# A change to a kernel

A Trainium2 kernel in raw Bass. Each change is traced through the code before it is run; then its result is given, and at the end why.

## The inputs

From the reference program:

~~~python
D_MODEL = 1024
BATCH = 1
SEQ = 256
DEPTH = 2
MOBA_HEADS = 8
HEAD_DIM = 64
MOBA_BLOCK = 256
MOBA_TOPK = 3
MOBA_Q_CHUNK = 16
MLA_HEADS = 8
MLA_Q_LORA = 384
MLA_KV_LORA = 256
MLA_NOPE = 64
MLA_ROPE = 32
MLA_V = 64
ROPE_THETA = 10000.0
DIFF_HEADS = 4
DIFF_QK = 64
DIFF_V = 2 * DIFF_QK
PLE_DIM = 256
Q_BLOCK = 128
NORM_EPS = 1e-5
NEG = -1e30
MOBA_W = MOBA_HEADS * HEAD_DIM
MLA_W = MLA_HEADS * MLA_V
DIFF_W = DIFF_HEADS * DIFF_V
DIFF_QK_W = DIFF_HEADS * 2 * DIFF_QK
IN_SIZES = (MOBA_W, MOBA_W, MOBA_W, MOBA_W,
            MLA_Q_LORA, MLA_KV_LORA, MLA_ROPE, MLA_W,
            DIFF_QK_W, DIFF_QK_W, DIFF_W, DIFF_W)
IN_WIDTH = sum(IN_SIZES)
N_BRANCH = 3
ALPHA = (2 * DEPTH) ** 0.25
BETA = (8 * DEPTH) ** -0.25
D_MIX = D_MODEL
GROUP_DIM = 64
W_A = D_MIX // 4
W_SSD = D_MIX // 2
W_CONF = D_MIX - W_A - W_SSD
A_CONV = 3
SSD_HEAD_DIM = 64
SSD_HEADS = W_SSD // SSD_HEAD_DIM
SSD_GROUPS = 2
SSD_STATE = 128
SSD_CONV = 4
SSD_CHUNK = 128
CONF_KERNEL = 31
def setup_inputs(seed=0):
    out = dict(first_inputs(seed))
    for name, value in second_inputs(seed + 1).items():
        if name != "x":
            out[name + "_2"] = value
    return out
def setup_inputs(seed=0):
    import zlib
    import numpy as np
    out = dict(_drawn_inputs(seed))
    spreads = {}
    factors = {'mla_q_norm_g': 8.0,
     'mla_kv_norm_g': 8.0,
     'diff_lambda': 2.862,
     'diff_subln_g': 8.0,
     'b_merge': 8.0,
     'conf_ln_g_2': 4.339,
     'conf_ln_b_2': 5.741,
     'norm_final_2': 8.107,
     'conv_ssd_b_2': 3.349,
     'ssd_norm_w_2': 3.432,
     'norm_ffn_2': 2.703}
    for name, (base, spread) in spreads.items():
        noise = np.random.default_rng([zlib.crc32(name.encode()), seed]).standard_normal(out[name].shape)
        drawn = base * np.exp(spread * noise) if base else spread * noise
        out[name] = __import__('jax').numpy.asarray(drawn.astype(out[name].dtype))
    for name, factor in factors.items():
        out[name] = (out[name] * factor).astype(out[name].dtype)
    return out
~~~

## The kernel

This version passes the check below. Parts that the changes do not touch are left out, as marked.

~~~python
from contextlib import ExitStack
import numpy as np
import concourse.bass as bass
from concourse import mybir
F32 = mybir.dt.float32
ACT = mybir.ActivationFunctionType
ALU = mybir.AluOpType
AX = mybir.AxisListType
P = 128
S = 256
TT = S // P
D = 1024
DT = D // P
LAYERS = 2
# ... lines 15 to 40 left out
Q_NM, Q_CA, Q_CS, Q_CSB, Q_DS, Q_NW, Q_CC, Q_CCB, Q_CG, Q_CB, Q_NF, Q_NL, Q_BC, P2_END = (
# ... lines 42 to 79 left out
    def at(self, turn, n):
        return turn * self.per + n
# ... lines 82 to 98 left out
    def wait_drained(self, eng, turn, name):
        g = self.index(name)
        s = self.drained[self.owner[g]]
        eng.wait_ge(s.h, s.at(turn, self.nth(g)))
# ... lines 103 to 105 left out
            self.wait_drained(eng, turn, self.names[g - BANKS])
        return g % BANKS
BATCHES = [("moba", 0), ("moba", 1), ("diff", 0), ("diff", 1), ("mla", 0), ("mla", 1)]
ORDER1 = [
# ... lines 110 to 116 stand in the diff
    ("az0", "v"), ("az1", "v"), ("V", 3), ("A", 4), ("bz0", "v"), ("bz1", "v"), ("B", 4),
    ("cz0", "v"), ("cz1", "v"), ("V", 4), ("A", 5), ("dn0", "v"), ("dn1", "v"),
    ("mg0", "a"), ("mg1", "a"), ("B", 5), ("mg2", "a"), ("mg3", "a"), ("V", 5),
] + [(f"ba{j}", "v") for j in range(4)] + [
# ... lines 121 to 124 left out
STEPS = ("A", "B", "V")
UNITS1 = (
# ... lines 127 to 132 left out
    + [x for n, w in enumerate(("w_a", "w_b", "w_c"))
# ... lines 134 to 138 left out
SPLIT1 = ([f"{h}{x}{n}" for h in "ad" for x in "qkv" for n in range(2)] + ["mc0", "mc1"]
          + [f"{z}z{n}" for z in "abc" for n in range(2)] + [f"mg{j}" for j in range(12)])
SPLIT2 = ["gg", "gv", "ac", "ax", "xb0", "xb1", "xb2", "xb3", "ab", "z0", "z1"]
KINDS1 = ["split" if name in ("w_in", "w_merge") and cols == 256 else "plain" for name, _, cols, _ in UNITS1]
assert KINDS1.count("split") == len(SPLIT1) and len(SPLIT1) % 2 == 0
# ... lines 144 to 152 stand in the diff
    return unit.rearrange("p (k t n) -> p t k n", t=2, n=P)[:, t]
def quarter(unit, k):
    return unit[:, k * 512:(k + 2) * 512]
def build_kernel(nc, a, out):
    ctx = ExitStack()
    with ctx:
# ... lines 159 to 164 left out
        def signal(name, per=0):
            return Signal(sem(name), per)
# ... lines 167 to 174 left out
        xT = sb("xT", [P, DT, S])
        m0 = ExitStack()
        xh = sb_r("x_high", [P, DT, S], m0)
        m0.close()
        sq = sb("sq", [P, DT, S])
# ... lines 180 to 202 left out
        peT = sb("peT", [P, 2, S], m1)
# ... lines 204 to 212 left out
        pleT, merged = aqk, dqk
# ... lines 214 to 217 left out
        cat = sb("cat", [P, DT, S], m2)
        rs2 = sb("rs2", [P, 4, S], m2)
        q2 = sb("q2", [P, P2_END], m2)
# ... lines 221 to 233 left out
        gc = sb("gc", [P, 2, S], m3)
        ap_ = sb("ap_", [P, 2, A_TAPS - 1 + S], m3)
        acs_b = sb("ac_sb", [P, 2, S], m3)
        ac_y = sb("ac_y", [P, 2, S], m3)
# ... lines 238 to 240 left out
        dtt = sb("dtt", [P, 8, TT * 8], m3)
        dtb = sb("dtb", [P, TT, 8, P], m3)
        acs = sb("acs", [P, TT, 8], m3)
# ... lines 244 to 247 left out
        yt = sb("yt", [P, 2, S], m3)
# ... lines 249 to 305 left out
        vlink = signal("vector_step", 34)
# ... lines 307 to 312 left out
        def views(b, n=2):
            return bank[b][:, :].rearrange("p (t s) -> p t s", t=n)
# ... lines 315 to 356 left out
        full2 = signal("group2_full", len(ORDER2))
        over_ready = signal("over_list_ready")
        @block.sync
        def _(sp):
# ... lines 361 to 373 left out
            for u, unit in enumerate(units2):
                s, n = slot_freed(kinds2, u) if u >= RING else (w_free, u + 1)
                sp.wait_ge(s.h, s.at(LAYERS, n))
# ... lines 377 to 424 left out
        d2v = signal("drained2_by_vector", sum(o == "v" for _, o in ORDER2))
        G2 = Groups(ORDER2, full2, d2a, d2v)
# ... lines 427 to 429 left out
        z_t = signal("gate_z_tanh", 2)
        dte, dtl, dta = signal("dt_exp", 1), signal("dt_ln", 1), signal("dt_done", 1)
        dtb_r = signal("dt_spread", 1)
# ... lines 433 to 440 stand in the diff
        ff_full, ff_t, ff_g, ff_h, ff_down = (signal(n) for n in (
            "ffn_full", "ffn_tanh", "ffn_gate_done", "ffn_h_ready", "ffn_down_done"))
        g_full, u_full, mo_t, mo_g, mo_h, hT_full, hT_ready = (signal(n, HS) for n in (
# ... lines 444 to 454 left out
        nrm = {n: signal("final_" + n) for n in ("sq", "full", "eps", "std", "rstd", "h")}
        fin_full = signal("result_full")
        @block.tensor
        def _(pe):
            owed = [None]
            def mm(dst, w, x, start, stop, share=False):
                ins = pe.matmul(dst, w, x, start=start, stop=stop, skip_group_check=share)
                if owed[0]:
                    ins.then_inc(owed[0].h, 1)
                    owed[0] = None
                return ins
# ... lines 466 to 497 left out
            def layer_body(layer):
# ... lines 499 to 505 left out
                def take(cols, k):
                    u = turn_to("plain")
                    s = landed[u % RING]
                    pe.wait_ge(s.h, s.at(layer, 16 * (u // RING + 1)))
                    return unit_view(u % RING, cols, k)
# ... lines 511 to 516 left out
                def begin(name):
                    return G1.wait_bank(pe, layer, name)
                def project(name, w, x, k, m=P, wait_x=None):
                    b = begin(name)
                    for t in range(2):
                        for kk in range(k):
                            if wait_x and t == 0 and kk % 2 == 0:
                                wait_x(kk // 2)
                            ins = mm(views(b)[0:m, t, :], w[:, kk, t * m:(t + 1) * m], x[:, kk, :],
                                     kk == 0, kk == k - 1)
                    ins.then_inc(full.h, 1)
# ... lines 528 to 591 left out
                for name, who in ORDER1:
# ... lines 593 to 609 left out
                    elif name == "ms":
                        G1.wait_drained(pe, layer, "mc2")
# ... lines 612 to 628 left out
                    elif name[:2] == "pl":
                        j = int(name[2])
                        if j == 0:
                            w = take(1024, 2)
                            G1.wait_drained(pe, layer, "pt")
# ... lines 634 to 638 left out
                    elif name[:1] == "r":
                        if name == "rk":
                            G1.wait_drained(pe, layer, "mc2")
# ... lines 642 to 681 left out
                    elif name[:2] == "ou":
                        project(name, take(256, 8), merged, 8, wait_x=None if name != "ou0" else (
                            lambda j: pe.wait_ge(mgd.h, mgd.at(layer, 5 + j))))
                    elif name[:2] == "pg":
                        project(name, take(256, 8), r1, 8, wait_x=None if name != "pg0" else (
# ... lines 687 to 696 left out
                    else:
                        split_project(begin(name), *take_split(name), wait_x if name == "aq0" else None)
# ... lines 699 to 712 left out
            def take(cols, k):
                u = turn_to("plain")
                unit_wait(pe, first_units + u)
                return unit_view(u % RING, cols, k)
# ... lines 717 to 723 left out
            def mixer(m):
                def begin(name):
                    return G2.wait_bank(pe, m, name)
                def project(name, w, x, k=DT):
                    b = begin(name)
                    for t in range(2):
                        for kk in range(k):
# ... lines 731 to 736 stand in the diff
                        if wait_x and kk % 2 == 0:
                            wait_x(kk // 2)
                        ins = mm(views(b)[:, t, :], ONES[width], src[:, kk, :], n == 0, n == len(tiles) - 1)
                    return ins
                for name, _ in ORDER2:
                    if name == "ms":
                        begin(name)
                        mean(name, sq, range(DT), wait_x=lambda j: pe.wait_ge(
                            sq_ready.h, sq_ready.at(m, j + 1))).then_inc(full2.h, 1)
                    elif name == "dt":
                        w = take(8, 8)
                        b = begin(name)
                        for t in range(TT):
                            for kk in range(DT):
                                ins = mm(bank[b][:, 8 * t:8 * t + 8], h[:, kk, t * P:(t + 1) * P],
                                         w[:, kk, :], kk == 0, kk == DT - 1)
                        ins.then_inc(full2.h, 1)
                    elif name == "acs":
                        pe.wait_ge(dta.h, dta.at(m, 1))
                        b = begin(name)
# ... lines 757 to 759 left out
                        mm(bank[b][:, 8:16], cst[:, C_TRI:C_TRI + P], x[:, 1, :], False, True).then_inc(
                            full2.h, 1)
                    elif name[:3] == "acb":
# ... lines 763 to 770 left out
                        ins.then_inc(full2.h, 1)
                    elif name[:2] == "xt":
# ... lines 773 to 778 left out
                        ins.then_inc(full2.h, 1)
                    elif name[:2] == "cb":
# ... lines 781 to 783 left out
                        b = begin(name)
                        mm(bank[b][:, 0:S], xc[:, 4 + g, 0:P], xc[:, 6 + g, :], True, True)
                        mm(bank[b][:, S:S + P], xc[:, 4 + g, P:S], xc[:, 6 + g, P:S], True, True).then_inc(full2.h, 1)
                    elif name in ("cm", "cv"):
                        s = cf_sum if name == "cm" else cf_sq
                        pe.wait_ge(s.h, s.at(m, 1))
                        begin(name)
                        mean(name, gc if name == "cm" else sq, (0, 1) if name == "cm" else (4, 5), 0, KV_LORA).then_inc(full2.h, 1)
                    elif name[:2] == "ys":
                        j = int(name[2])
                        if j == 0:
                            G2.wait_drained(pe, m, "xt1")
                        pe.wait_ge(em_r.h, em_r.at(m, 2 * j + 2))
                        b = begin(name)
# ... lines 798 to 801 left out
                        ins.then_inc(full2.h, 1)
                    elif name == "gn":
                        pe.wait_ge(yz_sq.h, yz_sq.at(m, 1))
                        begin(name)
                        mean(name, sq, (0, 1), 0, KV_LORA)
                        mean(name, sq, (2, 3), 1, KV_LORA).then_inc(full2.h, 1)
# ... lines 808 to 816 stand in the diff
                if n < 3:
                    G2.wait_drained(pe, n - 1, [f"wo{j}" for j in range(4) if G2.index(f"wo{j}") % BANKS == 0][0])
                for kk in range(DT):
                    if kk % 2 == 0:
                        pe.wait_ge(nrm["sq"].h, 4 * (n - 1) + kk // 2 + 1)
                    ins = mm(views(0)[:, 0, :], ONES[D], sq[:, kk, :], kk == 0, kk == DT - 1)
# ... lines 823 to 825 left out
            def down(w, x):
                for kk in range(2):
                    for t in range(DT):
# ... lines 829 to 855 left out
            down(take(1024, 2), hf[:, 0]).then_inc(ff_down.h, 1)
# ... lines 857 to 977 left out
        def _(act):
            def fn(dst, src, func, **kw):
                return nc.scalar.activation(dst, src, func, **kw)
# ... lines 981 to 1002 left out
            def layer_body(layer):
                def drain(name, dst, scale=1.0, rows=slice(0, P)):
                    b = G1.wait_full(act, layer, name)
                    copy(dst, views(b)[rows], scale).then_inc(dr_a.h, 1)
# ... lines 1007 to 1026 left out
                def after(name):
                    split1(layer, SPLIT1.index(name) + 2)
                def gate_tanh(names, first):
                    for i, name in enumerate(names):
# ... lines 1031 to 1033 left out
                        fn(tmp[:, i, :], bank[b][:, :], ACT.Tanh, scale=0.5).then_inc(z_tanh.h, 1)
# ... lines 1035 to 1046 left out
                drain("aq0", aqk[:, 0:2, :], scale)
                after("aq0")
                drain("aq1", aqk[:, 2:4, :], scale)
# ... lines 1050 to 1052 left out
                drain("av0", av[:, :, 0:S])
                after("av0")
                drain("av1", av[:, :, S:512])
                after("av1")
                act.wait_ge(lamp.h, lamp.at(layer, 1))
                fn(lam[:, 0:2], lam[:, 0:2], ACT.Exp).then_inc(lame.h, 1)
                exps(0)
                drain("dq0", dqk[:, 0:2, :], scale)
                after("dq0")
                drain("dq1", dqk[:, 2:4, :], scale)
                after("dq1")
                take_turned(0)
                after("dk0")
                after("dk1")
                take_y(0)
                exps(1)
                drain("dv0", dv[:, :, 0:S])
                after("dv0")
                drain("dv1", dv[:, :, S:512])
                after("dv1")
                take_turned(1)
                for i, name in enumerate(("mc0", "mc1")):
                    b = G1.wait_full(act, layer, name)
                    copy(cq[:, 2 * i:2 * i + 2, :], views(b))
                    fn(gates[:, 2 * i:2 * i + 2, :], views(b), ACT.Square).then_inc(dr_a.h, 1)
                take_y(1)
                exps(2)
                b = G1.wait_full(act, layer, "mc2")
# ... lines 1081 to 1091 stand in the diff
                for j in range(4):
# ... lines 1093 to 1100 stand in the diff
                take_turned(3)
                gate_tanh(("az0", "az1"), 0)
                take_y(3)
                act.wait_ge(y_ready.h, y_ready.at(layer, 4))
                fn(gates[:, 0:4, :], y[:, 8:12, :], ACT.Square).then_inc(dn_sq.h, 1)
# ... lines 1106 to 1112 left out
                fn(rstd[:, :, :], rstd[:, :, :], ACT.Sqrt).then_inc(dn_std.h, 1)
# ... lines 1114 to 1120 left out
                after("mg3")
                for j in range(4, 12):
                    merge_gate(j)
                for j in range(4):
                    drain(f"ou{j}", ou[:, 2 * j:2 * j + 2, :], 0.5)
                for j in range(4):
# ... lines 1127 to 1129 left out
                    fn(tmp[:, j % 2, :], bank[b][:, :], ACT.Tanh, scale=0.5).then_inc(dr_a.h, 1)
                    if j >= 2:
                        after(f"mg{8 + j}")
                for j in range(4):
# ... lines 1134 to 1137 left out
                    fn(sq[:, 2 * j:2 * j + 2, :], r1[:, 2 * j:2 * j + 2, :], ACT.Square).then_inc(ln_sq.h, 1)
                G1.wait_drained(act, layer, "lv")
                fn(rstd[:, 0, :], rstd[:, 0, :], ACT.Sqrt).then_inc(ln_std.h, 1)
                for t in range(DT):
                    act.wait_ge(normed.h, normed.at(layer, t + 1))
                    fn(xT[:, t, :], r1[:, t, :], ACT.Identity, bias=par[:, P_LB + t:P_LB + t + 1]).then_inc(
# ... lines 1144 to 1151 left out
            def after(m, name):
                i = m * (len(SPLIT2) + 2 * FD) + SPLIT2.index(name)
                def free(t):
                    if t == 0:
                        act.wait_ge(used.h, first_splits + i + 1)
                    else:
                        G2.wait_full(act, m, name)
                if i + 2 < len(split_at2):
                    split2(i + 2, free)
# ... lines 1161 to 1164 left out
            def mixer(m):
# ... lines 1166 to 1171 left out
                G2.wait_drained(act, m, "ms")
                fn(rs2[:, 0, :], rs2[:, 0, :], ACT.Sqrt).then_inc(std_ready.h, 1)
                high_parts(2 * m)
                b = G2.wait_full(act, m, "gg")
                fn(ta[:, 0], views(b), ACT.Tanh, scale=0.5).then_inc(d2a.h, 1)
                after(m, "gg")
                after(m, "gv")
                b = G2.wait_full(act, m, "ac")
                copy(acs_b[:, :, :], views(b)).then_inc(d2a.h, 1)
                after(m, "ac")
                after(m, "ax")
                act.wait_ge(pad0, 3)
                for j in range(4):
                    b = G2.wait_full(act, m, f"xb{j}")
                    copy(xp[:, 2 * j:2 * j + 2, SSD_TAPS - 1:], views(b)).then_inc(d2a.h, 1)
                    after(m, f"xb{j}")
                after(m, "ab")
# ... lines 1189 to 1194 stand in the diff
                fn(dtt[:, 2, :], dtt[:, 1, :], ACT.Exp).then_inc(dte.h, 1)
                act.wait_ge(dt_w.h, dt_w.at(m, 1))
                fn(dtt[:, 4, :], dtt[:, 3, :], ACT.Ln).then_inc(dtl.h, 1)
                for j in range(2):
                    b = G2.wait_full(act, m, f"z{j}")
# ... lines 1200 to 1221 stand in the diff
            def norm(n):
                for j in range(4):
                    if n < 3:
                        G2.wait_drained(act, n - 1, f"wo{j}")
                    square(j).then_inc(nrm["sq"].h, 1)
                act.wait_ge(nrm["eps"].h, n)
                fn(rs2[:, 0, :], rs2[:, 0, :], ACT.Sqrt).then_inc(nrm["std"].h, 1)
# ... lines 1229 to 1238 left out
            with act.Fori(0, FD // 2) as jj:
                for half in range(2):
                    act.wait_ge(ff_full.h, jj * 4 + (2 * half + 1))
                    fn(ta[:, half], views(2 * half), ACT.Tanh, scale=0.5).then_inc(ff_t.h, 1)
# ... lines 1243 to 1245 left out
            fn(ta[:, 0], views(0), ACT.Tanh, scale=0.5).then_inc(ff_t.h, 1)
# ... lines 1247 to 1251 left out
            fn(lg[:, :, 6, 0:1], lg[:, :, 5, 0:1], ACT.Exp).then_inc(rt_exp.h, 1)
# ... lines 1253 to 1258 left out
            def tanh(turn, s):
                act.wait_ge(g_full.h, turn * HS + s + 1)
                fn(ta[:, 0], views(0), ACT.Tanh, scale=0.5).then_inc(mo_t.h, 1)
# ... lines 1262 to 1316 left out
        def _(dve):
            link_at = [0, 0]
            def tt_(dst, x, z, op):
                return nc.vector.tensor_tensor(dst, x, z, op)
            def ts(dst, x, s1, s2=None, op0=ALU.mult, op1=None):
                if op1 is None:
                    return nc.vector.tensor_scalar(dst, x, s1, None, op0)
                return nc.vector.tensor_scalar(dst, x, s1, s2, op0, op1)
            def stt(dst, x, s1, z, op0, op1):
                return nc.vector.scalar_tensor_tensor(out=dst, in0=x, scalar=s1, in1=z, op0=op0, op1=op1)
            turn = [0]
            def link(ins):
                link_at[0] += 1
                ins.then_inc(vlink.h, 1)
                dve.wait_ge(vlink.h, vlink.at(turn[0], link_at[0]))
            def layer_body(layer):
                turn[0] = layer
                def drain(name, dst):
                    b = G1.wait_full(dve, layer, name)
                    nc.vector.tensor_copy(dst, views(b)).then_inc(dr_v.h, 1)
# ... lines 1337 to 1372 left out
                def x_low(i):
                    dve.wait_ge(xh_ready.h, xh_ready.at(layer, i + 1))
                    pair = slice(2 * i, 2 * i + 2)
                    tt_(xl[:, pair, :], xT[:, pair, :], xh[:, pair, :].bitcast(F32), ALU.subtract).then_inc(
# ... lines 1377 to 1384 left out
                drain("ak0", aqk[:, 4:6, :])
                drain("ak1", aqk[:, 6:8, :])
                dve.wait_ge(par_in.h, par_in.at(layer, par_in.per))
                ts(par2[:, 0:24], par[:, P_BM:P_BM + 24], 0.5).then_inc(halfb.h, 1)
# ... lines 1389 to 1396 left out
                drain("dk0", dqk[:, 4:6, :])
                drain("dk1", dqk[:, 6:8, :])
                softmax(1)
                softmax(2)
                b = G1.wait_full(dve, layer, "ms")
                ts(rstd[:, 0:2, :], views(b), 1e-6, None, ALU.add).then_inc(dr_v.h, 1)
# ... lines 1403 to 1438 left out
                for j in range(2):
                    b = G1.wait_full(dve, layer, f"dn{j}")
                    ts(rstd[:, 2 * j:2 * j + 2, :], views(b), 1e-5, None, ALU.add).then_inc(dr_v.h, 1)
# ... lines 1442 to 1448 left out
                for c, br in enumerate("abc"):
                    for j in range(4):
# ... lines 1451 to 1454 left out
                        if c == 0:
                            stt(dst, g, 1.0, views(b), ALU.add, ALU.mult).then_inc(dr_v.h, 1)
                            continue
                        u = tmp[:, j % 2, :].rearrange("p (t s) -> p t s", t=2)
                        stt(u, g, 1.0, views(b), ALU.add, ALU.mult).then_inc(dr_v.h, 1)
# ... lines 1460 to 1467 left out
                for j in range(4):
# ... lines 1469 to 1471 left out
                    stt(merged[:, 2 * j:2 * j + 2, :], u, 0.5, r1[:, 2 * j:2 * j + 2, :], ALU.mult, ALU.add).then_inc(
                        r2_ready.h, 1)
                b = G1.wait_full(dve, layer, "lm")
                for j in range(4):
                    pair = slice(2 * j, 2 * j + 2)
                    tt_(r1[:, pair, :], merged[:, pair, :], views(b)[:, 0:1, :].broadcast_to([P, 2, S]),
                        ALU.subtract).then_inc((centred if j < 3 else dr_v).h, 1)
                b = G1.wait_full(dve, layer, "lv")
                ts(rstd[:, 0, :], views(b)[:, 0, :], 1e-5, None, ALU.add).then_inc(dr_v.h, 1)
# ... lines 1481 to 1490 left out
            def low_part(k, n):
                dve.wait_ge(hh_ready.h, hh_ready.at(k, n + 1))
                pair = slice(2 * n, 2 * n + 2)
                tt_(hl[:, pair, :], h[:, pair, :], hh[:, pair, :].bitcast(F32), ALU.subtract).then_inc(
                    hl_ready.h, 1)
            def mixer(m):
                def drain(name):
                    return G2.wait_full(dve, m, name)
# ... lines 1499 to 1502 left out
                b = drain("ms")
                ts(rs2[:, 0, :], views(b)[:, 0, :], 1e-5, None, ALU.add).then_inc(d2v.h, 1)
# ... lines 1505 to 1515 left out
                b = drain("gv")
                G2.wait_drained(dve, m, "gg")
                stt(gp[:, :, CONF_TAPS - 1:], ta[:, 0], 1.0, views(b), ALU.add, ALU.mult).then_inc(d2v.h, 1)
                G2.wait_drained(dve, m, "gv")
                def conv(dsts, srcs, cols, bias, k0, k1):
                    for k in range(k0, k1):
                        for dst, src, c, bb in zip(dsts, srcs, cols, bias):
                            x = src[:, k:k + S]
                            if k == 0 and bb is not None:
                                ins = ts(dst, x, q2[:, c:c + 1], q2[:, bb:bb + 1], ALU.mult, ALU.add)
                            elif k == 0:
                                ins = ts(dst, x, q2[:, c:c + 1])
                            else:
                                ins = stt(dst, x, q2[:, c + k:c + k + 1], dst, ALU.mult, ALU.add)
# ... lines 1530 to 1532 left out
                def conf(k0, k1):
                    return conv([gc[:, t, :] for t in range(2)], [gp[:, t, :] for t in range(2)],
                                [Q_CC + CONF_TAPS * t for t in range(2)], [Q_CCB, Q_CCB + 1], k0, k1)
                link(conf(0, 16))
                b = drain("ax")
                G2.wait_drained(dve, m, "ac")
                tt_(ap_[:, :, A_TAPS - 1:], acs_b[:, :, :], views(b), ALU.mult).then_inc(d2v.h, 1)
                G2.wait_drained(dve, m, "ax")
                conv([ac_y[:, t, :] for t in range(2)], [ap_[:, t, :] for t in range(2)],
                     [Q_CA + A_TAPS * t for t in range(2)], [None, None], 0, A_TAPS).then_inc(vlink.h, 1)
                link_at[0] += 1
                conf(16, CONF_TAPS).then_inc(cf_sum.h, 1)
                for j in range(4):
                    G2.wait_drained(dve, m, f"xb{j}")
                    conv([xc[:, t, :] for t in (2 * j, 2 * j + 1)], [xp[:, t, :] for t in (2 * j, 2 * j + 1)],
                         [Q_CS + SSD_TAPS * t for t in (2 * j, 2 * j + 1)],
# ... lines 1549 to 1554 stand in the diff
                    bc[:, 0:8].unsqueeze(1).broadcast_to([P, TT, 8]), ALU.add).then_inc(d2v.h, 1)
                G2.wait_drained(dve, m, "dt")
                stt(dtt[:, 1, :], dtt[:, 0, :], -1.0, dtt[:, 0, :], ALU.mult, ALU.min).then_inc(dt_neg.h, 1)
                dve.wait_ge(dte.h, dte.at(m, 1))
                ts(dtt[:, 3, :], dtt[:, 2, :], 1.0, None, ALU.add).then_inc(dt_w.h, 1)
                silu_x(m, 3)
                dve.wait_ge(dt_w.h, dt_w.at(m, 1))
                link(ts(dtt[:, 5, :], dtt[:, 3, :], 1.0, None, ALU.is_equal))
                dve.wait_ge(dtl.h, dtl.at(m, 1))
                tt_(dtt[:, 4, :], dtt[:, 4, :], dtt[:, 5, :], ALU.add)
                link(stt(dtt[:, 3, :], dtt[:, 3, :], -1.0, dtt[:, 5, :], ALU.add, ALU.add))
                link(nc.vector.reciprocal(dtt[:, 3, :], dtt[:, 3, :]))
                link(tt_(dtt[:, 4, :], dtt[:, 4, :], dtt[:, 3, :], ALU.mult))
                link(tt_(dtt[:, 4, :], dtt[:, 4, :], dtt[:, 2, :], ALU.mult))
                link(stt(dtt[:, 6, :], dtt[:, 0, :], 0.0, dtt[:, 4, :], ALU.max, ALU.add))
                stt(dtt[:, 7, :].rearrange("p (t e) -> p t e", t=TT),
                    dtt[:, 6, :].rearrange("p (t e) -> p t e", t=TT), -1.0,
                    bc[:, 8:16].unsqueeze(1).broadcast_to([P, TT, 8]), ALU.mult, ALU.mult).then_inc(dta.h, 1)
                dve.wait_ge(dta.h, dta.at(m, 1))
                nc.vector.tensor_copy(dtb[:, :, :, :].rearrange("p t e k -> p (t e) k"),
                                      dtt[:, 7, :].unsqueeze(2).broadcast_to([P, TT * 8, P])).then_inc(dtb_r.h, 1)
                b = drain("ab")
                dve.wait_ge(vlink.h, vlink.at(LAYERS, link_at[0]))
                tt_(cat[:, 0:2, :], views(b), ac_y[:, :, :], ALU.mult).then_inc(d2v.h, 1)
                for j in range(2):
# ... lines 1580 to 1588 stand in the diff
                    mask = cst[:, C_MASKT:C_MASKT + S]
                    for t in range(2):
                        e = 2 * j + t
                        stt(em[:, e, 0:S], views(b)[:, t, :], acs[:, 0, e:e + 1], mask, ALU.subtract, ALU.add)
                        ins = stt(em[:, e, S:384], views(b)[:, t, P:S], acs[:, 1, e:e + 1], mask[:, 0:P],
                                  ALU.subtract, ALU.add)
                    ins.then_inc(d2v.h, 1)
                for t in range(TT):
                    b = drain(f"xt{t}")
# ... lines 1598 to 1612 stand in the diff
                        k = 2 * j + t
                        ins = stt(cat[:, 2 + k, :], xc[:, k, :], q2[:, Q_DS + k:Q_DS + k + 1], views(b)[:, t, :],
                                  ALU.mult, ALU.add)
# ... lines 1616 to 1639 stand in the diff
                G2.wait_drained(dve, m, "wo3")
            def silu_x(m, j):
                dve.wait_ge(xc_t.h, xc_t.at(m, j + 1))
                stt(xc[:, 2 * j:2 * j + 2, :], xth[:, 2 * j:2 * j + 2, :], 1.0, xc[:, 2 * j:2 * j + 2, :],
                    ALU.add, ALU.mult).then_inc(xc_done.h, 1)
            def norm(n, dst, w):
                dve.wait_ge(nrm["full"].h, n)
                ts(rs2[:, 0, :], views(0)[:, 0, :], 1e-5, None, ALU.add).then_inc(nrm["eps"].h, 1)
                dve.wait_ge(nrm["std"].h, n)
                link(nc.vector.reciprocal(rs2[:, 0, :], rs2[:, 0, :]))
                for t in range(DT):
                    ins = stt(dst[:, t, :], xT[:, t, :], q2[:, w + t:w + t + 1], rs2[:, 0, :], ALU.mult, ALU.mult)
# ... lines 1652 to 1664 left out
            with dve.Fori(0, FD // 2) as jj:
                for half in range(2):
                    dve.wait_ge(ff_t.h, jj * 2 + (half + 1))
                    stt(tb[:, half], ta[:, half], 1.0, views(2 * half), ALU.add, ALU.mult).then_inc(ff_g.h, 1)
                    dve.wait_ge(ff_g.h, jj * 2 + (half + 1))
                    dve.wait_ge(ff_full.h, jj * 4 + (2 * half + 2))
                    stt(hf[:, half], tb[:, half], 0.5, views(2 * half + 1), ALU.mult, ALU.mult).then_inc(ff_h.h, 1)
            dve.wait_ge(ff_t.h, FD)
            stt(tb[:, 0], ta[:, 0], 1.0, views(0), ALU.add, ALU.mult).then_inc(ff_g.h, 1)
            dve.wait_ge(ff_g.h, FD)
            dve.wait_ge(ff_full.h, 2 * FD)
            stt(hf[:, 0], tb[:, 0], 0.5, views(1), ALU.mult, ALU.mult).then_inc(ff_h.h, 1)
# ... lines 1677 to 1695 left out
            tt_(lg[:, :, 5, 0:1], lg[:, :, 4, 1:2], lg[:, :, 4, 0:1], ALU.subtract).then_inc(rt_top.h, 1)
# ... lines 1697 to 1726 left out
            ts(over_n[:, :], over[:, 2, 0:4], float(EXPERTS - 1), None, ALU.min).then_inc(over_ready.h, 1)
# ... lines 1728 to 1730 left out
            def silu_gate(turn, s):
                dve.wait_ge(mo_t.h, turn * HS + s + 1)
                stt(tb[:, 0], ta[:, 0], 1.0, views(0), ALU.add, ALU.mult).then_inc(mo_g.h, 1)
# ... lines 1734 to 1737 left out
            def low(turn, q, s=0):
                u = [n for n, kind in enumerate(KINDS_E) if kind == "split"][q]
                for k in (0, 2):
                    dve.wait_ge(eh_done.h, turn * 56 + s * 8 + (2 * q + k // 2 + 1))
                    tt_(quarter(ewl[:, q % 2], k), quarter(ring_e[:, slot_e(u)], k),
                        quarter(ewh[:, q % 2], k).bitcast(F32), ALU.subtract).then_inc(ev_done.h, 1)
            def gathered_low(turn, half):
                dve.wait_ge(xg_ready.h, xg_ready.at(turn, half + 1))
                part = slice(4 * half, 4 * half + 4)
                tt_(xgl[:, part, :], views(5 + half, 4), xgh[:, part, :].bitcast(F32), ALU.subtract).then_inc(
# ... lines 1748 to 1801 left out
        def _(pool):
# ... lines 1803 to 1812 left out
            def low(slot, q_slot, hi_at):
                for t in range(2):
                    pool.wait_ge(hi_done.h, hi_at + t)
                    nc.gpsimd.tensor_tensor(half_of(wlo[:, q_slot, :], t), half_of(ring[:, slot, :], t),
                                            half_of(whi[:, q_slot, :], t).bitcast(F32), ALU.subtract).then_inc(
# ... lines 1818 to 1820 left out
            with pool.Fori(0, LAYERS) as layer:
                pool.wait_ge(x_ready.h, x_ready.at(layer, DT))
# ... lines 1823 to 1830 left out
            for m in range(LAYERS):
# ... lines 1832 to 1838 left out
                pool.dma_start(q2[:, :], a["params2"][m, :, :]).then_inc(par2_in.h, 16)
# ... lines 1840 to 1848 left out
            def low_e(turn, q, s=0):
                u = [n for n, kind in enumerate(KINDS_E) if kind == "split"][q]
                for k in (0, 2):
                    pool.wait_ge(eh_done.h, turn * 56 + s * 8 + (2 * q + k // 2 + 1))
                    nc.gpsimd.tensor_tensor(quarter(ewl[:, q % 2], k), quarter(ring_e[:, slot_e(u)], k),
                                            quarter(ewh[:, q % 2], k).bitcast(F32), ALU.subtract).then_inc(
# ... lines 1855 to 1905 left out
~~~

## The check

Each version is built for the chip and then run in the instruction-level simulator with its race detector on. The run must end, and the outputs must be finite and agree with the reference within bounds. A version can fail by a data race, a semaphore race, a deadlock, NaN or inf, wrong values, a read of memory that it has not written, or a refusal by the build. The simulator fills memory that was never written with NaN and refuses most reads of bytes that still belong to an earlier tile.

## Change 1, to the kernel above

~~~diff
--- before.py
+++ after.py
@@ -110,7 +110,7 @@
     ("aq0", "a"), ("aq1", "a"), ("ak0", "v"), ("ak1", "v"), ("av0", "a"), ("av1", "a"), ("A", 0),
     ("dq0", "a"), ("dq1", "a"), ("B", 0), ("dk0", "v"), ("dk1", "v"), ("V", 0), ("A", 1),
     ("dv0", "a"), ("dv1", "a"), ("B", 1), ("mc0", "a"), ("mc1", "a"), ("V", 1), ("A", 2),
-    ("mc2", "a"), ("ms", "v"), ("B", 2), ("pt", "a"), ("pl0", "a"), ("pl1", "a"), ("pl2", "a"),
+    ("mc2", "a"), ("pt", "a"), ("pl0", "a"), ("pl1", "a"), ("ms", "v"), ("B", 2), ("pl2", "a"),
     ("pl3", "a"), ("V", 2), ("A", 3), ("uq0", "a"), ("uq1", "a"), ("uq2", "a"), ("uq3", "a"),
     ("rk", "v"), ("rq0", "v"), ("rq1", "v"), ("kn0", "a"), ("kn1", "a"), ("kn2", "a"),
     ("kn3", "a"), ("rq2", "v"), ("rq3", "v"), ("mv0", "v"), ("mv1", "v"), ("B", 3),
@@ -144,9 +144,9 @@
 SPLIT_AT = [u for u, kind in enumerate(KINDS1) if kind == "split"]
 ORDER2 = ([("ms", "v"), ("gg", "a"), ("gv", "v"), ("ac", "a"), ("ax", "v")]
           + [(f"xb{j}", "a") for j in range(4)]
-          + [("dt", "v"), ("ab", "v"), ("z0", "v"), ("z1", "v"), ("acs", "v")]
+          + [("dt", "v"), ("ab", "v"), ("cm", "v"), ("z0", "v"), ("z1", "v"), ("cv", "v"), ("acs", "v")]
           + [(f"acb{j}", "v") for j in range(4)]
-          + [("xt0", "v"), ("xt1", "v"), ("cb0", "a"), ("cb1", "a"), ("cm", "v"), ("cv", "v"),
+          + [("xt0", "v"), ("xt1", "v"), ("cb0", "a"), ("cb1", "a"),
              ("ys0", "v"), ("ys1", "v"), ("gn", "v")]
           + [(f"wo{j}", "v") for j in range(4)])
 def half_of(unit, t):
@@ -433,8 +433,8 @@
         em_exp, em_r = signal("decay_exp", 4), signal("decay_cb", 4)
         cf_sum, cf_sq, cf_std, cf_half, cf_t, cf_done = (signal(n, 1) for n in (
             "conf_conv", "conf_squares", "conf_std", "conf_scaled", "conf_tanh", "conf_done"))
-        yz_r, yz_sq, yz_std, yn_done = (signal(n, 1) for n in (
-            "yz_ready", "yz_squares", "yz_std", "yn_done"))
+        yz_r, yz_sq, yz_std, yn_done = (signal(n, k) for n, k in (
+            ("yz_ready", 1), ("yz_squares", 1), ("yz_std", 1), ("yn_done", 2)))
         x_up = signal("x_updated")
         pad0 = sem("pads_cleared")
         b1_end = (LAYERS + 1) * DT
@@ -731,6 +731,15 @@
                             ins = mm(views(b)[:, t, :], w[:, kk, t * P:(t + 1) * P], x[:, kk, :],
                                      kk == 0, kk == k - 1)
                     ins.then_inc(full2.h, 1)
+                def project_out(name, w):
+                    b = begin(name)
+                    for t in range(2):
+                        for n, kk in enumerate((0, 1, 6, 7, 2, 3, 4, 5)):
+                            if name == "wo0" and t == 0 and kk in (2, 4):
+                                pe.wait_ge(yn_done.h, yn_done.at(m, kk // 2))
+                            ins = mm(views(b)[:, t, :], w[:, kk, t * P:(t + 1) * P], cat[:, kk, :],
+                                     n == 0, n == DT - 1)
+                    ins.then_inc(full2.h, 1)
                 def mean(name, src, tiles, t=0, width=D, wait_x=None):
                     b = G2.index(name) % BANKS
                     for n, kk in enumerate(tiles):
@@ -808,9 +817,8 @@
                     elif name[:2] == "wo":
                         if name == "wo0":
                             G2.wait_drained(pe, m, "ab")
-                            pe.wait_ge(yn_done.h, yn_done.at(m, 1))
                             pe.wait_ge(cf_done.h, cf_done.at(m, 1))
-                        project(name, take(256, 8), cat)
+                        project_out(name, take(256, 8))
                     else:
                         split_project(begin(name), *take_split(full2), wait_h(2 * m) if name == "gg" else None)
             def norm(n):
@@ -1081,11 +1089,13 @@
                 copy(cq[:, 4, :], views(b)[:, 0, :])
                 fn(gates[:, 4, :], views(b)[:, 0, :], ACT.Square)
                 copy(kr[HD:MLA_D, :], views(b)[HD:MLA_D, 1, :]).then_inc(dr_a.h, 1)
+                drain("pt", peT[:, :, :])
+                for j in range(2):
+                    drain(f"pl{j}", pleT[:, 2 * j:2 * j + 2, :])
                 G1.wait_drained(act, layer, "ms")
                 fn(rstd[:, 0:2, :], rstd[:, 0:2, :], ACT.Sqrt).then_inc(ms_std.h, 1)
                 take_turned(2)
-                drain("pt", peT[:, :, :])
-                for j in range(4):
+                for j in range(2, 4):
                     drain(f"pl{j}", pleT[:, 2 * j:2 * j + 2, :])
                 take_y(2)
                 exps(3)
@@ -1093,8 +1103,8 @@
                     drain(f"uq{j}", qb[0:MLA_D, 2 * j:2 * j + 2, :], MLA_D ** -0.5, slice(0, MLA_D))
                 for j in range(4):
                     drain(f"kn{j}", kb[0:HD, 2 * j:2 * j + 2, :], 1.0, slice(0, HD))
-                after("mc0")
-                after("mc1")
+                    if j % 2:
+                        after(f"mc{j // 2}")
                 act.wait_ge(kroped.h, kroped.at(layer, 1))
                 copy(kb[HD:MLA_D, :, :], kr[HD:MLA_D, :].unsqueeze(1).broadcast_to([ROPE, HEADS, S])).then_inc(
                     kall.h, 1)
@@ -1189,6 +1199,8 @@
                 for j in range(4):
                     act.wait_ge(xc_half.h, xc_half.at(m, j + 1))
                     fn(xth[:, 2 * j:2 * j + 2, :], xc[:, 2 * j:2 * j + 2, :], ACT.Tanh).then_inc(xc_t.h, 1)
+                G2.wait_drained(act, m, "cm")
+                fn(sq[:, 4:6, :], gc[:, :, :], ACT.Square).then_inc(cf_sq.h, 1)
                 act.wait_ge(dt_neg.h, dt_neg.at(m, 1))
                 act.wait_ge(par2_in.h, par2_in.at(m, par2_in.per))
                 fn(bc[:, 8:16], bc[:, 8:16], ACT.Exp)
@@ -1200,22 +1212,20 @@
                     if j == 0:
                         G2.wait_drained(act, m, "gv")
                     fn(ta[:, j], views(b), ACT.Tanh, scale=0.5).then_inc(z_t.h, 1)
+                G2.wait_drained(act, m, "cv")
+                fn(rs2[:, 1, :], rs2[:, 1, :], ACT.Sqrt).then_inc(cf_std.h, 1)
+                act.wait_ge(cf_half.h, cf_half.at(m, 1))
+                fn(yt[:, :, :], gc[:, :, :], ACT.Tanh).then_inc(cf_t.h, 1)
                 for j in range(4):
                     G2.wait_drained(act, m, f"acb{j}")
                     fn(em[:, 2 * j:2 * j + 2, :], em[:, 2 * j:2 * j + 2, :], ACT.Exp).then_inc(em_exp.h, 1)
                 for g in range(2):
                     b = G2.wait_full(act, m, f"cb{g}")
                     copy(cbm[:, g, :], bank[b][:, 0:384]).then_inc(d2a.h, 1)
-                G2.wait_drained(act, m, "cm")
-                fn(sq[:, 4:6, :], gc[:, :, :], ACT.Square).then_inc(cf_sq.h, 1)
-                G2.wait_drained(act, m, "cv")
-                fn(rs2[:, 1, :], rs2[:, 1, :], ACT.Sqrt).then_inc(cf_std.h, 1)
                 act.wait_ge(yz_r.h, yz_r.at(m, 1))
                 fn(sq[:, 0:4, :], cat[:, 2:6, :], ACT.Square).then_inc(yz_sq.h, 1)
                 G2.wait_drained(act, m, "gn")
                 fn(rs2[:, 2:4, :], rs2[:, 2:4, :], ACT.Sqrt).then_inc(yz_std.h, 1)
-                act.wait_ge(cf_half.h, cf_half.at(m, 1))
-                fn(yt[:, :, :], gc[:, :, :], ACT.Tanh).then_inc(cf_t.h, 1)
                 if m == 0:
                     after(m, "z0")
                     after(m, "z1")
@@ -1549,6 +1559,8 @@
                          [Q_CSB + t for t in (2 * j, 2 * j + 1)], 0, SSD_TAPS).then_inc(xc_half.h, 1)
                     if j:
                         silu_x(m, j - 1)
+                b = drain("cm")
+                tt_(gc[:, :, :], gc[:, :, :], views(b)[:, 0:1, :].broadcast_to([P, 2, S]), ALU.subtract).then_inc(d2v.h, 1)
                 b = drain("dt")
                 v2 = dtt[:, 0, :].rearrange("p (t e) -> p t e", t=TT)
                 tt_(v2, bank[b][:, 0:16].rearrange("p (t e) -> p t e", t=TT),
@@ -1580,9 +1592,19 @@
                     b = drain(f"z{j}")
                     dve.wait_ge(z_t.h, z_t.at(m, j + 1))
                     stt(sz[:, 2 * j:2 * j + 2, :], ta[:, j], 1.0, views(b), ALU.add, ALU.mult).then_inc(d2v.h, 1)
+                b = drain("cv")
+                ts(rs2[:, 1, :], views(b)[:, 0, :], 1e-5, None, ALU.add).then_inc(d2v.h, 1)
                 b = drain("acs")
                 nc.vector.tensor_copy(acs[:, :, :], bank[b][:, 0:16].rearrange("p (t e) -> p t e", t=TT)).then_inc(
                     d2v.h, 1)
+                dve.wait_ge(cf_std.h, cf_std.at(m, 1))
+                link(nc.vector.reciprocal(rs2[:, 1, :], rs2[:, 1, :]))
+                for t in range(2):
+                    ins = stt(gc[:, t, :], gc[:, t, :], q2[:, Q_CG + t:Q_CG + t + 1], rs2[:, 1, :], ALU.mult, ALU.mult)
+                link(ins)
+                for t in range(2):
+                    ins = ts(gc[:, t, :], gc[:, t, :], q2[:, Q_CB + t:Q_CB + t + 1], None, ALU.add)
+                ins.then_inc(cf_half.h, 1)
                 G2.wait_drained(dve, m, "acs")
                 for j in range(4):
                     b = drain(f"acb{j}")
@@ -1598,15 +1620,13 @@
                     tt_(xdt[:, t, :].rearrange("p (e d) -> p e d", d=HD),
                         bank[b][:, :].rearrange("p (e d) -> p e d", d=HD),
                         dtt[:, 6, 8 * t:8 * t + 8].unsqueeze(2).broadcast_to([P, 8, HD]), ALU.mult).then_inc(d2v.h, 1)
+                dve.wait_ge(cf_t.h, cf_t.at(m, 1))
+                stt(cat[:, 6:8, :], yt[:, :, :], 1.0, gc[:, :, :], ALU.add, ALU.mult).then_inc(cf_done.h, 1)
                 for j in range(4):
                     dve.wait_ge(em_exp.h, em_exp.at(m, j + 1))
                     G2.wait_drained(dve, m, f"cb{j // 2}")
                     tt_(em[:, 2 * j:2 * j + 2, :], em[:, 2 * j:2 * j + 2, :],
                         cbm[:, j // 2:j // 2 + 1, :].broadcast_to([P, 2, 384]), ALU.mult).then_inc(em_r.h, 1)
-                b = drain("cm")
-                tt_(gc[:, :, :], gc[:, :, :], views(b)[:, 0:1, :].broadcast_to([P, 2, S]), ALU.subtract).then_inc(d2v.h, 1)
-                b = drain("cv")
-                ts(rs2[:, 1, :], views(b)[:, 0, :], 1e-5, None, ALU.add).then_inc(d2v.h, 1)
                 for j in range(2):
                     b = drain(f"ys{j}")
                     for t in range(2):
@@ -1616,24 +1636,15 @@
                     ins.then_inc(d2v.h, 1)
                 G2.wait_drained(dve, m, "ys1")
                 stt(cat[:, 2:6, :], sz[:, :, :], 0.5, cat[:, 2:6, :], ALU.mult, ALU.mult).then_inc(yz_r.h, 1)
-                dve.wait_ge(cf_std.h, cf_std.at(m, 1))
-                link(nc.vector.reciprocal(rs2[:, 1, :], rs2[:, 1, :]))
-                for t in range(2):
-                    ins = stt(gc[:, t, :], gc[:, t, :], q2[:, Q_CG + t:Q_CG + t + 1], rs2[:, 1, :], ALU.mult, ALU.mult)
-                link(ins)
-                for t in range(2):
-                    ins = ts(gc[:, t, :], gc[:, t, :], q2[:, Q_CB + t:Q_CB + t + 1], None, ALU.add)
-                ins.then_inc(cf_half.h, 1)
                 b = drain("gn")
                 ts(rs2[:, 2:4, :], views(b), 1e-5, None, ALU.add).then_inc(d2v.h, 1)
                 dve.wait_ge(yz_std.h, yz_std.at(m, 1))
-                link(nc.vector.reciprocal(rs2[:, 2:4, :], rs2[:, 2:4, :]))
-                for t in range(4):
-                    ins = stt(cat[:, 2 + t, :], cat[:, 2 + t, :], q2[:, Q_NW + t:Q_NW + t + 1], rs2[:, 2 + t // 2, :],
-                              ALU.mult, ALU.mult)
-                ins.then_inc(yn_done.h, 1)
-                dve.wait_ge(cf_t.h, cf_t.at(m, 1))
-                stt(cat[:, 6:8, :], yt[:, :, :], 1.0, gc[:, :, :], ALU.add, ALU.mult).then_inc(cf_done.h, 1)
+                for g in range(2):
+                    link(nc.vector.reciprocal(rs2[:, 2 + g, :], rs2[:, 2 + g, :]))
+                    for t in (2 * g, 2 * g + 1):
+                        ins = stt(cat[:, 2 + t, :], cat[:, 2 + t, :], q2[:, Q_NW + t:Q_NW + t + 1], rs2[:, 2 + g, :],
+                                  ALU.mult, ALU.mult)
+                    ins.then_inc(yn_done.h, 1)
                 for j in range(4):
                     b = drain(f"wo{j}")
                     tt_(xT[:, 2 * j:2 * j + 2, :], xT[:, 2 * j:2 * j + 2, :], views(b), ALU.add).then_inc(d2v.h, 1)
~~~

### Trace

1. The hunks in order:
 - ORDER1: `ms` and step `("B", 2)` move behind `pt`, `pl0`, `pl1`.
 - ORDER2: `cm` goes behind `ab`, and `cv` behind `z1`. The length stays 31.
 - `yn_done` gets 2 increments per mixer.
 - PE: new `project_out`, which reads `cat` tiles as 0, 1, 6, 7, 2, 3, 4, 5.
 - ACT layer: `pt`, `pl0`, `pl1` drain before the `ms` square root. `after("mc0")` and `after("mc1")` move into the `kn` loop.
 - ACT mixer: the `sq[:, 4:6]` square, the `rs2[:, 1]` root and the `yt` tanh move earlier.
 - DVE mixer: the `cm` drain goes before `dt`, the `cv` drain before `acs`, the gc normalisation before `acb`, and the `cat[:, 6:8]` write before the `em_r` loop. The final reciprocal is split by g.

2. ORDER1. ACT drains run mc2, pt, pl0, pl1, then pl2, pl3, the same as the "a" entries of the list. DVE's `ms` still comes after its `dk` drains and before `rk`. `pl0` writes `pleT`, which is `aqk`. The moba score steps `("A", 0)` and `("A", 1)` stand earlier in the PE list, and matmuls start and complete in program order, so `wait_full` on `pl0` covers their reads. PE's `ms` waits `G1.wait_drained(pe, layer, "mc2")`, and ACT makes that increment before `pt`. No cycle appears in the printed lines.

3. The `after` moves. `after("mc0")` now follows kn1 and `after("mc1")` follows kn3. The call order of the split turns is unchanged. The body of `split1` is left out, so only its order can be checked.

4. `yn_done`. Increments come at g=0 (after `cat` 2 and 3) and at g=1 (after 4 and 5). PE waits at kk=2 for `at(m, 1)` and at kk=4 for `at(m, 2)`. For m=0 these are 1 and 2, for m=1 they are 3 and 4. Tiles 6 and 7 are covered by `cf_done`, and so are tiles 0 and 1, which DVE writes before it. The accumulation starts at n=0 and ends at n=7. This part is sound.

5. Drain counting in the mixer. The wait is `s = self.drained[self.owner[g]]` followed by `eng.wait_ge(s.h, s.at(turn, self.nth(g)))`. There is one semaphore per owner, and the value is a group's rank among its owner's groups. The per-turn size is `sum(o == "v" for _, o in ORDER2)`. The increments therefore carry no name, and the draining engine has to drain in ORDER2 order. The body of `nth` is left out; a rank is the only reading under which the old waits and this semaphore fit.

6. DVE ranks in the new ORDER2 are ms 1, gv 2, ax 3, dt 4, ab 5, cm 6, z0 7, z1 8, cv 9, acs 10, acb0 to acb3 11 to 14. Do the DVE's drains follow this? The old code ran ms, gv, ax, dt, ab, z0, z1, acs, acb, xt, cm, cv, ys, gn, which matched its list. The new code runs ms, gv, ax, then `b = drain("cm")` with `.then_inc(d2v.h, 1)`, then dt, and later ab. The list has dt, ab, cm. The orders differ.

7. Run for m=0. After ax, d2v is 3. The xb convolutions and `silu_x` use other signals. `drain("cm")` waits for PE's full count 12, which PE reaches through dt, ab and cm in its own order with `cf_sum` at 1. The subtraction on `gc` raises d2v to 4. The dt addition then writes `dtt[:, 0, :]` and is to raise d2v to 5. Next comes `G2.wait_drained(dve, m, "dt")`, a wait for 4. The cm subtraction has met it already, so it no longer waits for the dt addition.

8. The very next DVE instruction is `stt(dtt[:, 1, :], dtt[:, 0, :], -1.0, dtt[:, 0, :], ...)`. It reads the 16 columns that the instruction just in front of it writes. Does queue order alone cover that? The Trainium skill's VectorE page says that the DRAIN does not make a same-engine read-after-write safe when no semaphore stands between two consecutive Vector ops. It names an intervening op as one remedy, and here none intervenes. Adjacent dependent ops in the printed DVE code go through `link` or a named wait. The pair in question has lost its wait, so the write and read of `dtt[:, 0, :]` are unordered.

9. The same miscount seen from ACT. After the four xc tanhs ACT reaches `G2.wait_drained(act, m, "cm")`, rank 6. Only cm and dt have been counted, so d2v is 5. The sixth increment is that of `ab`. DVE reaches `ab` only after `dve.wait_ge(dte.h, dte.at(m, 1))`. ACT increments `dte` after the square that stands behind the wait for 6. ACT waits for DVE's ab drain and DVE waits for ACT's exp, so this is a deadlock. It lies later in the DVE's stream than the pair in step 8.

10. The remaining places. The early `sq[:, 4:6]` write is behind ACT's own `G2.wait_drained(act, m, "ms")`, and `cv`'s mean waits on `cf_sq`. The `cv` drain, placed after z1 and before acs, agrees with the list. `link` counts are kept in Python and the mixers are unrolled, so the additional link moves the later counts along; the 34 belongs to the layer body, which gains none. `yt` is written after `cf_half`, and its DVE reader waits `cf_t`. In the split norm, each g reads its own slice `rs2[:, 2 + g]` after its link.

11. Weighing. The drain order for `cm` against ORDER2 breaks at least two things in mixer 0. The adjacent unordered read of `dtt[:, 0, :]` comes first and does not depend on engine timing, since DVE itself has made the fourth increment before. The cycle between ACT's wait for 6 and DVE's wait for `dte` follows if the run gets that far. The forecast is a data race on `dtt`, with the deadlock as the close alternative should the checker let the pair go by.

Verdict before the run: it fails with a data race (chance of passing: 4 in 100).

### Result

The version failed with a data race.

~~~text
RaceCondition: Single-core race (core 0)
READ(dtt) without proper synchronization with prior op WRITE(dtt) which is DVE instruction #494, but this READ is only synchronized with DVE instructions through #493.
Prior Instruction I-8380 : DVE TensorTensor wait:S[group2_full]>=10 out=[dt.float32@dtt_set:[[128, 128], [1, 16]]] in=[dt.float32@bank1_set:[[512, 128], [1, 16]], dt.float32@q2_set+146:[[162, 128], [0, 2], [1, 8]]] op=AluOpType.add  update:S[drained2_by_vector]++1
Current Instruction I-8382 : DVE TensorScalarPtr wait:S[drained2_by_vector]>=4 out=[dt.float32@dtt_set+16:[[128, 128], [1, 16]]] in=[dt.float32@dtt_set:[[128, 128], [1, 16]], -1, dt.float32@dtt_set:[[128, 128], [1, 16]]] op0=AluOpType.mult reverse0=False op1=AluOpType.min reverse1=False apply_transpose=False is_tensor_scalar_addr=False is_scalar_tensor_tensor=True is_tensor_tensor_scan=False negate_second_output=False  update:S[dt_neg_abs]++1
~~~

## Trying a fix

Step 8 found this fault: the message's READ(dtt), with drained2_by_vector>=4, overtakes the dt write, instruction #494. ORDER2 must rank `cm` before `dt`, as DVE drains them. Moving only DVE's `cm` drain behind `ab` would keep step 9's cycle, so the list is the place.

~~~diff
--- before.py
+++ after.py
@@ -145,5 +145,5 @@
 ORDER2 = ([("ms", "v"), ("gg", "a"), ("gv", "v"), ("ac", "a"), ("ax", "v")]
           + [(f"xb{j}", "a") for j in range(4)]
-          + [("dt", "v"), ("ab", "v"), ("cm", "v"), ("z0", "v"), ("z1", "v"), ("cv", "v"), ("acs", "v")]
+          + [("cm", "v"), ("dt", "v"), ("ab", "v"), ("z0", "v"), ("z1", "v"), ("cv", "v"), ("acs", "v")]
           + [(f"acb{j}", "v") for j in range(4)]
           + [("xt0", "v"), ("xt1", "v"), ("cb0", "a"), ("cb1", "a"),
~~~

DVE ranks become cm 4, dt 5, ab 6, so the dtt read waits for 5 and ACT's square for 4, before it owes `dte`. PE now meets `cf_sum` before dt and ab, but DVE raises that signal without needing either group, so no cycle appears. The length stays 31. The remaining risk is a fault in the moved `after` calls or in storage shared by left-out lines, which the first message could have hidden. Chance of passing: 82 in 100.

The patched version passed the check.

The patched version passed and was not run on a chip. The run confirms that `cm` before `dt` in `ORDER2` removes the reported race, and it ended without the deadlock of step 9. The patch cures the fault and keeps the hoists. PE's dt and ab groups now queue behind the `cf_sum` wait. Moving DVE's ab and cm drains together between `dt_neg` and the `dte` wait would also fit the unpatched list.

## Why change 1 failed

The rule comes from the code. `wait_drained` compares one counter per draining engine with the group's place among that engine's groups in `ORDER2`, so the drains must run in list order. Before the change, `cm` was drained after `xt1`, as its list said, so the fourth increment was the dt addition's own and the wait covered the pair.

A chip is at risk too. The Trainium skill's VectorE page says the DRAIN does not make a same-engine read-after-write safe, and reports stale tail columns between consecutive ops. Here the two ops are adjacent and only 16 columns wide.

The trace in hindsight. The forecast was right, by the right cause. Steps 5 to 7 decided it, and step 8 named the very pair reported. The full count 12 for `cm` agrees with the message's 10 for `dt`, two groups earlier.

The result confirms the inferred meaning of the left-out `nth`: the message prints a wait for 4. The deadlock of step 9 was not reached in the failing run. By the code it stands there: ACT waits for 6, DVE reaches 5 and then waits for `dte`. The patched version lacks it, since `cm` now has rank 4 and DVE drains it before the `dte` wait. Steps 2 and 3 leaned on left-out bodies; the patched version passed with those moves in place, but no run tested them alone.

To carry over. When a drain moves in a kernel whose drain waits are ranks on one counter per engine, list that engine's drains in code order beside its entries in the order table. At the first mismatch, see which instruction's increment now meets each wait.
